# A change to a kernel

A Trainium2 kernel in raw Bass. Each change is traced through the code before it is run; then its result is given, and at the end why.

## The inputs

From the reference program:

~~~python
D_MODEL = 1024
BATCH = 1
SEQ = 256
DEPTH = 2
CHUNK = 64
Q_BLOCK = 128
ROPE_THETA = 500000.0
HEAD_DIM = 64
MLA_HEADS = 8
DIFF_HEADS = 4
FOX_HEADS = 4
D_MIX = (MLA_HEADS + DIFF_HEADS + FOX_HEADS) * HEAD_DIM
MLA_Q_RANK = 384
MLA_KV_RANK = 256
MLA_NOPE = 64
MLA_ROPE = 32
MLA_V = HEAD_DIM
DIFF_QK = HEAD_DIM // 2
DIFF_V = HEAD_DIM
DIFF_ROT = DIFF_QK // 4
DIFF_W = DIFF_HEADS * HEAD_DIM
FOX_W = FOX_HEADS * HEAD_DIM
IN_SPLITS = (MLA_Q_RANK, MLA_KV_RANK, MLA_ROPE,
             DIFF_W, DIFF_W, DIFF_W,
             FOX_W, FOX_W, FOX_W, FOX_HEADS)
IN_COLS = MLA_Q_RANK + MLA_KV_RANK + MLA_ROPE + 3 * DIFF_W + 3 * FOX_W + FOX_HEADS
N_EXPERTS = 16
N_GROUPS = 4
GROUP_SIZE = N_EXPERTS // N_GROUPS
TOP_K = 2
D_EXPERT = 512
DEEPNORM_ALPHA = (2 * DEPTH) ** 0.25
DEEPNORM_BETA = (8 * DEPTH) ** -0.25
LN_EPS = 1e-5
RMS_EPS = 1e-6
NEG_INF = -1e30
F32 = jnp.float32
DEPTH_2 = 1
QBLK = 128
EPS = 1e-6
REC_HEADS = 4
REC_DK = 128
REC_DV = 128
ATT_HEADS = 8
def setup_inputs(seed=0):
    out = dict(first_inputs(seed))
    for name, value in second_inputs(seed + 1).items():
        if name != "x":
            out[name + "_2"] = value
    return out
def setup_inputs(seed=0):
    import zlib
    import numpy as np
    out = dict(_drawn_inputs(seed))
    spreads = {}
    factors = {'mla_q_norm_g': 8.0,
     'mla_kv_norm_g': 3.451,
     'diff_lam_k1': 3.684,
     'diff_subln_g': 2.792,
     'norm1_g_2': 3.137,
     'norm2_g_2': 5.682,
     'lb_logits_2': 6.311,
     'rec_out_g_2': 8.0,
     'q_norm_g_2': 8.0,
     'k_norm_g_2': 8.0,
     'idx_k_norm_g_2': 3.944,
     'idx_k_norm_b_2': 5.08,
     'attn_out_g_2': 8.0,
     'b_rg_2': 6.687,
     'b_re_2': 8.0}
    for name, (base, spread) in spreads.items():
        noise = np.random.default_rng([zlib.crc32(name.encode()), seed]).standard_normal(out[name].shape)
        drawn = base * np.exp(spread * noise) if base else spread * noise
        out[name] = jnp.asarray(drawn.astype(out[name].dtype))
    for name, factor in factors.items():
        out[name] = (out[name] * factor).astype(out[name].dtype)
    return out
~~~

## The kernel

This version passes the check below. Parts that the changes do not touch are left out, as marked.

~~~python
from contextlib import ExitStack, contextmanager
import math
import numpy as np
import concourse.bass as bass
from concourse import mybir
F32 = mybir.dt.float32
I32 = mybir.dt.int32
U32 = mybir.dt.uint32
ALU = mybir.AluOpType
ACT = mybir.ActivationFunctionType
AX = mybir.AxisListType.X
P = 128
SEQ = 256
TILES = SEQ // P
D = 1024
DC = D // P
DEPTH = 2
HEADS = 8
CHUNK = 64
NEG = -1e30
MLA_Q, MLA_KV, MLA_ROPE, MLA_NOPE = 384, 256, 32, 64
MLA_QK = MLA_NOPE + MLA_ROPE
DIFF_QK, DIFF_ROT, DIFF_HEADS = 32, 8, 4
FOX_HEADS = 4
HD = 64
# ... lines 26 to 31 left out
BUCKETS = 32
# ... lines 33 to 37 left out
CAP = 64
SLOT = 4096
SLOTS = 6
BANKS, BANK = 8, 512
TAB = {}
# ... lines 43 to 72 left out
    pair = (s // (2 * size) == t // (2 * size)) & (s // size % 2 == 0) & (t // size % 2 == 1)
# ... lines 74 to 80 left out
SCRATCH = {"mod": (6 * D,), "bias_rows": (HEADS * P * 2 * SEQ + 2 * SEQ,)}
def bucket_table():
    rel = np.arange(-(SEQ - 1), SEQ)
# ... lines 84 to 119 left out
    def send(self, eng, pairs):
        for dst, src in pairs:
            eng.dma_start(dst, src).then_inc(self.sem, 16)
        self.sent += len(pairs)
    def arrive(self, eng):
        eng.wait_ge(self.sem, 16 * self.sent)
def build(nc, a, scratch, outs, stop=None):
    ctx = ExitStack()
    with ctx:
        def sb(name, shape, dt=F32):
            return ctx.enter_context(nc.sbuf_tensor(name, shape, dt))
# ... lines 131 to 139 left out
        small = sb("small", [P, 512])
        index = sb("index", [P, 16], U32)
        crowded = sb("crowded", [P, 1], I32)
        ps = ctx.enter_context(nc.psum_tensor("ps", [P, BANKS, BANK], F32))
# ... lines 144 to 146 left out
        ident, upto, before, ones = (table(x) for x in ("ident", "upto", "before", "ones"))
# ... lines 148 to 189 left out
        small_loads = Small(ctx.enter_context(nc.semaphore("small_loads")))
# ... lines 191 to 193 left out
        def stage(*names):
            with ExitStack() as s:
                sems = [s.enter_context(nc.semaphore(x)) for x in names]
                with nc.Block(no_gpsimd_drain=True) as block:
                    yield sems, block
                for x in sems:
                    nc.sync.sem_clear(x)
        class Chain:
            def __init__(self, eng, sem):
                self.eng, self.sem, self.n = eng, sem, 0
            def __call__(self, ins):
                ins.then_inc(self.sem, 1)
                self.n += 1
                self.eng.wait_ge(self.sem, self.n)
        V, S, G, T = nc.vector, nc.scalar, nc.gpsimd, nc.tensor
        def bc(x, dims, at):
            return x.unsqueeze(at).broadcast_to(tuple(dims))
# ... lines 211 to 233 left out
                def _(act):
                    for b in range(0, banks, 2):
                        copy(act, b, act_copied, lambda o, i: S.activation(o, i, ACT.Copy))
                @block.vector
                def _(dve):
                    for b in range(1, banks, 2):
                        copy(dve, b, dve_copied, V.tensor_copy)
        def project_stage(xT, chunks, jobs, sync=None):
            with stage("group_done", "act_copied", "dve_copied") as ((group_done, act_copied, dve_copied), block):
                copied = (act_copied, dve_copied)
# ... lines 244 to 253 left out
                def _(sp):
                    ring.feed(sp, ring.used)
                    if sync is not None:
                        sync(sp)
                @block.tensor
                def _(pe):
                    for i, (u, lo, width, _) in enumerate(jobs):
                        w = ring.view(u, chunks)
                        pe.wait_ge(ring.landed[u % SLOTS], ring.landings(u))
                        for t in range(TILES):
                            if i >= BANKS // 2:
                                pe.wait_ge(copied[t], i - BANKS // 2 + 1)
                            for c in range(chunks):
                                last = T.matmul(ps[:, (TILES * i + t) % BANKS, 0:width],
# ... lines 268 to 270 left out
                            last.then_inc(sem, by)
                def copy(eng, t, op):
                    for i, (_, _, width, dst) in enumerate(jobs):
                        sem, value, _ = signals[i, t]
                        eng.wait_ge(sem, value)
                        op(dst(t), ps[:, (TILES * i + t) % BANKS, 0:width]).then_inc(copied[t], 1)
                @block.scalar
                def _(act):
                    copy(act, 0, lambda o, i: S.activation(o, i, ACT.Copy))
                @block.vector
# ... lines 281 to 287 stand in the diff
                    link = Chain(dve, chain)
                    for t in range(TILES):
# ... lines 290 to 405 stand in the diff
            link(V.tensor_copy(pos, positions_i[:, :]))
            turns = small[:, 96:176].rearrange("p (t c f) -> p t c f", t=TILES, c=2)
            a0, n0 = TAB["freq_mla"][0], (MLA_ROPE + DIFF_ROT) // 2
# ... lines 409 to 415 left out
            for t in range(TILES):
# ... lines 417 to 422 left out
                z = ang[:, t, 0, :]
                link(V.tensor_scalar(z, x, math.pi / 2, None, ALU.add))
# ... lines 425 to 441 stand in the diff
        router_w = par[:, 4948:5076].rearrange("p (c e) -> p c e", c=DC)
        cond, cond_silu = par[:, 5076:5084], par[:, 5084:5092]
        def par_at(names, name):
            at, n = names[name]
# ... lines 446 to 455 left out
        with stage("start", "cond_done") as ((start, cond_done), block):
            @block.sync
            def _(sp):
                sp.dma_start(h[:, :, :], a["x"][0].rearrange("(t p) n -> p t n", p=P)).then_inc(start, 16)
                sp.dma_start(tab[:, :], a["tab"]).then_inc(start, 16)
                ring.feed(sp, 0)
                sp.wait_ge(start, 80)
            @block.scalar
            def _(act):
                for dst, src in norm_pairs("ln1", a["ln_in_g"], a["ln_in_b"]):
                    act.dma_start(dst, src).then_inc(start, 16)
                with nc.allow_non_contiguous_dma("256 positions"):
                    act.dma_start(positions_i[:, :], a["positions"].rearrange("o (t p) -> p (o t)", p=P))\
                        .then_inc(start, 16)
            @block.gpsimd
            def _(pool):
                with nc.allow_non_contiguous_dma("1024 elements"):
                    pool_loads.send(pool, layer_pairs(0) + [
                        (cond, a["c_2"].rearrange("o (c p) -> p (o c)", p=P)),
                        (router_w, a["router_w"].rearrange("(c p) e -> p c e", p=P))])
# ... lines 476 to 479 left out
            def _(sp):
                pool_loads.arrive(sp)
            @block.scalar
            def _(act):
                S.activation(trig[:, :, :, :], ang, ACT.Sin).then_inc(sines, 1)
# ... lines 485 to 487 left out
                def _(sp):
                    sp.dma_start(outs[0].rearrange("(t p) n -> p t n", p=P), h[:, :, :]).then_inc(store, 16)
                    sp.wait_ge(store, 16)
# ... lines 491 to 572 left out
        def experts_stage(first, tokens, pairs):
# ... lines 574 to 592 left out
            with stage(*names) as (sems, block):
# ... lines 594 to 599 left out
                def _(pool):
                    pool_loads.send(pool, pairs)
                    pool_loads.arrive(pool)
# ... lines 603 to 733 left out
                def _(dve):
# ... lines 735 to 752 left out
                    with dve.Else():
# ... lines 754 to 759 left out
                        with dve.Fori(0, PAIRS) as i:
# ... lines 761 to 765 left out
                            dve.wait_ge(turned, i + 1)
                            V.tensor_copy(selT, ps[:, 7, 0:SEQ]).then_inc(selT_done, 1)
# ... lines 768 to 771 left out
                            dve.wait_ge(unit_used, i * SLOTS + (first + 6))
# ... lines 773 to 779 left out
        def turn_h(sync=None):
            turn_stage(lambda t, c: h[:, t, c * P:(c + 1) * P], DC, P, hT, sync)
# ... lines 782 to 788 stand in the diff
            return mix
        def modulation_stage(units, part):
            n = len(units)
            assert ring.used == units[0]
            first, ring.used = units[0], ring.after(units[-1])
            row = par[0:1, 0:n * 512]
            partial = par[:, 2 * D:4 * D].rearrange("p (i n) -> p i n", i=n)
            names = ("cond_done", "copied", "summed", "added")
            with stage(*names) as ((cond_done, copied, summed, added), block):
                @block.sync
                def _(sp):
                    ring.feed(sp, ring.used)
# ... lines 801 to 807 stand in the diff
                    for i, u in enumerate(units):
                        w = ring.view(u, DC)
                        pe.wait_ge(landed[u % SLOTS], ring.landings(u))
                        for c in range(DC):
                            g = c % 4
                            last = T.matmul(ps[32 * g:32 * g + 32, i, :], cond_silu[:, c:c + 1]
                                            .broadcast_to((P, 32)), w[:, c, :], start=c < 4, stop=c >= 4)
                        last.then_inc(unit_used, ring.after(u) - u)
                    for i in range(n):
                        pe.wait_ge(copied, i + 1)
                        T.matmul(ps[0:1, 4 + i, :], table("quarters"), partial[:, i, :], start=True, stop=True)\
                            .then_inc(summed, 1)
                @block.scalar
                def _(act):
                    S.activation(cond_silu, cond, ACT.Silu).then_inc(cond_done, 1)
                    for i, u in enumerate(units):
                        act.wait_ge(unit_used, ring.after(u))
                        S.activation(partial[:, i, :], ps[:, i, :], ACT.Copy).then_inc(copied, 1)
                @block.vector
                def _(dve):
                    for i in range(n):
                        dve.wait_ge(summed, i + 1)
                        x = row[:, 512 * i:512 * (i + 1)]
                        V.tensor_tensor(x, x, ps[0:1, 4 + i, :], ALU.add).then_inc(added, 1)
        def ada_pair(part):
            return [(par[0:1, 0:2048], a["b_ada_2"][0:1, 2048 * part:2048 * (part + 1)])]
# ... lines 834 to 837 left out
        p2 = lambda name: par_at(PAR2, name)
        mod_in = region(10 * D, 2, D)
# ... lines 840 to 850 left out
        for l in range(DEPTH):
# ... lines 852 to 858 left out
            base = TILES * IN1
            kv = region(base, TILES, HEADS, 128)
            qT, kT = region(base + 2048, HEADS, SEQ), region(base + 4096, HEADS, SEQ)
            prob, probT = region(base + 6144, HEADS, SEQ), region(base + 8192, TILES * HEADS, P)
# ... lines 863 to 868 left out
            q96 = region(base + 6144, TILES, HEADS, MLA_QK)
# ... lines 870 to 874 left out
            project_stage(cT[:, 3:5, :], 2, [(ukv, o, 512, lambda t, o=o: kv_flat[:, t, o:o + 512])
# ... lines 876 to 905 stand in the diff
            turn_stage(lambda t, i: z[:, t, d0 + 32 * i:d0 + 32 * i + 32], HEADS, DIFF_QK, qT)
            turn_stage(lambda t, i: z[:, t, d0 + 256 + 32 * i:d0 + 256 + 32 * i + 32], HEADS, DIFF_QK, kT,
                       send_ada(1))
            lam = small[:, 500:501]
            with stage("chain", "asked", "answered") as ((chain, asked, answered), block):
# ... lines 911 to 913 left out
                def _(dve):
                    link = Chain(dve, chain)
                    link(V.tensor_tensor(w, lams[:, :, 0, :], lams[:, :, 1, :], ALU.mult))
                    V.tensor_reduce(small[:, 192:194], w, AX, ALU.add).then_inc(asked, 1)
                    dve.wait_ge(answered, 1)
                    link(V.tensor_tensor(small[:, 196:197], small[:, 194:195], small[:, 195:196], ALU.subtract))
                    link(V.tensor_scalar(lam, small[:, 196:197], lam_init, None, ALU.add))
                @block.scalar
# ... lines 922 to 934 stand in the diff
            if ada:
                modulation_stage(ada[4:8], 1)
            rms_stage([(out8[:, t, 8:12, :], out8[:, t, 8:12, :], 1e-6, [bc(p1("sub_g"), (P, 4, HD), 1)])
                       for t in range(TILES)], region(base, 2048))
# ... lines 939 to 944 left out
            fox = region(base, TILES, FOX_HEADS, SEQ)
# ... lines 946 to 961 left out
                def _(act):
                    act.wait_ge(asked, 1)
                    S.activation(e, n, ACT.Exp).then_inc(answered, 1)
                    act.wait_ge(answered, 1)
                    S.activation(e, e, ACT.Ln, bias=1.0).then_inc(answered, 1)
            with stage("summed", "chain") as ((summed, chain), block):
                @block.tensor
                def _(pe):
                    T.matmul(ps[:, 0, 0:4], upto, log_f[:, 0, :], start=True, stop=True)
                    T.matmul(ps[:, 1, 0:4], ones, log_f[:, 0, :], start=True, stop=False)
                    T.matmul(ps[:, 1, 0:4], upto, log_f[:, 1, :], start=False, stop=True).then_inc(summed, 1)
                    for i in range(FOX_HEADS):
                        f = [log_f[:, t, i:i + 1].broadcast_to((P, P)) for t in range(TILES)]
                        row = ps[:, 2 + i, :]
                        T.matmul(row[:, 0:P], f[0], upto, start=True, stop=True)
                        T.matmul(row[:, P:SEQ], f[0], ones, start=True, stop=False)
                        T.matmul(row[:, P:SEQ], f[1], upto, start=False, stop=True).then_inc(summed, 1)
                @block.vector
                def _(dve):
                    link = Chain(dve, chain)
                    dve.wait_ge(summed, 1)
                    link(V.tensor_copy(cum, ps[:, 0:2, 0:4]))
                    for i in range(FOX_HEADS):
                        dve.wait_ge(summed, i + 2)
                        for t in range(TILES):
                            link(V.tensor_scalar(fox[:, t, i, :], ps[:, 2 + i, 0:SEQ], -1.0, cum[:, t, i:i + 1],
                                                 ALU.mult, ALU.add))
# ... lines 989 to 996 stand in the diff
            layer_norm_stage(1e-5, p1("ln1_g"), p1("ln1_b"), mix)
# ... lines 998 to 1002 left out
            with stage("scores") as ((scores,), block):
                @block.scalar
                def _(act):
                    S.activation(small[:, 0:32].rearrange("p (t e) -> p t e", t=TILES), ps[:, 0:2, 0:16],
                                 ACT.Sigmoid).then_inc(scores, 1)
# ... lines 1008 to 1014 left out
                return
# ... lines 1016 to 1031 stand in the diff
        project_stage(hT, DC, [(u, 0, min(512, IN2 - 512 * i), lambda t, i=i: z[:, t, 512 * i:min(512 * i + 512, IN2)])
                               for i, u in enumerate(plan2["in"])],
                      lambda sp: (small_loads.send(sp, [(logits[:, i, :], every(a["lb_logits_2"][i], 512))
                                                        for i in range(2)]), small_loads.arrive(sp)))
# ... lines 1036 to 1040 left out
        with stage("chain", "asked", "answered") as ((chain, asked, answered), block):
            @block.scalar
            def _(act):
                S.activation(k_rows, z[:, :, 512:1024], ACT.Sigmoid).then_inc(answered, 1)
                act.wait_ge(asked, 1)
                S.activation(logits, logits, ACT.Exp).then_inc(answered, 1)
                S.activation(z[:, :, 0:512], z[:, :, 0:512], ACT.Silu).then_inc(answered, 1)
                act.wait_ge(asked, 3)
                S.activation(z[:, :, 512:1024], z[:, :, 512:1024], ACT.Ln).then_inc(answered, 1)
# ... lines 1050 to 1066 left out
        for i in range(REC_HEADS):
            names = ("spanned", "grown", "spread_done", "paired", "chain", "masked", "summed")
            with stage(*names) as ((spanned, grown, spread_done, paired, chain, masked, summed), block):
                qT, kT = recT[:, 0, i, :], recT[:, 1, i, :]
# ... lines 1071 to 1132 left out
            def _(act):
                S.activation(z[:, :, 1536:2048], z[:, :, 1536:2048], ACT.Silu).then_inc(gated, 1)
# ... lines 1135 to 1140 left out
        buckets, rel = p2("buckets")[0:BUCKETS], p2("rel")[0:BUCKETS]
        with stage("spread_rows", "copied_rows", "stored") as ((spread_rows, copied_rows, stored), block):
            @block.tensor
            def _(pe):
                for i in range(HEADS):
                    T.matmul(ps[:, i, :], rel[:, i:i + 1].broadcast_to((BUCKETS, P)), buckets,
                             start=True, stop=True).then_inc(spread_rows, 1)
            @block.scalar
            def _(act):
                for i in range(HEADS):
                    act.wait_ge(spread_rows, i + 1)
                    S.activation(bias_rows[:, i, :], ps[:, i, :], ACT.Copy).then_inc(copied_rows, 1)
# ... lines 1153 to 1186 left out
            def _(act):
                act.wait_ge(moment, 1)
                S.activation(small[:, 22:24], small[:, 20:22], ACT.Sqrt).then_inc(rooted, 1)
        turn_stage(lambda t, i: z[:, t, 3584 + HD * i:3584 + HD * (i + 1)], HEADS, HD, iqT)
        turn_stage(lambda t, i: z[:, t, 4096:4160], 1, HD, ikT)
        with stage("scored", "chain") as ((scored, chain), block):
            @block.tensor
            def _(pe):
                for t in range(TILES):
                    for i in range(HEADS):
                        last = T.matmul(ps[:, 4 * t + i // 2, (i % 2) * SEQ:(i % 2 + 1) * SEQ],
                                        iqT[0:HD, i, t * P:(t + 1) * P], ikT[0:HD, 0, :], start=True, stop=True)
                    last.then_inc(scored, 1)
            @block.vector
            def _(dve):
                link = Chain(dve, chain)
                weighed = region(z_n + 2048, HEADS, SEQ)
                best = small[:, 0:8]
                for t in range(TILES):
                    dve.wait_ge(scored, t + 1)
# ... lines 1207 to 1210 left out
                    link(V.tensor_tensor(work[:, t, :], work[:, t, :], masks["chunk_mask"][:, t, :], ALU.add))
# ... lines 1212 to 1215 left out
                    bias = z[:, t, 0:HEADS * SEQ].rearrange("p (h k) -> p h k", k=SEQ)
                    link(V.tensor_tensor(bias, bias, bc(work[:, t, :], (P, HEADS, SEQ), 1), ALU.add))
        qT, kT, prob = (region(z_n + 2048 * i, HEADS, SEQ) for i in range(3))
        probT = room.rearrange("p (j q) -> p j q", q=P)
# ... lines 1220 to 1227 stand in the diff
            vector_stage(lambda link: link(V.tensor_copy(h[:, :, :], mixed)))
            finish_here()
            return
        norm_g, shift, scale = (region((4 + i) * D, D) for i in range(3))
# ... lines 1232 to 1236 left out
        def add_gated(gate, rows):
            def program(link):
                for t in range(TILES):
                    link(V.tensor_tensor(rows[:, t, :], rows[:, t, :], gate, ALU.mult))
                    link(V.tensor_tensor(h[:, t, :], h[:, t, :], rows[:, t, :], ALU.add))
# ... lines 1242 to 1248 stand in the diff
            base = 288
            @block.scalar
            def _(act):
                for t in range(TILES):
                    act.wait_ge(asked, 2 * t + 1)
                    S.activation(small[:, 24:28], small[:, 20:24], ACT.Exp).then_inc(answered, 1)
                    act.wait_ge(asked, 2 * t + 2)
                    S.activation(small[:, 29:30], small[:, 28:29], ACT.Exp).then_inc(answered, 1)
# ... lines 1257 to 1292 left out
    for name, value in given.items():
        value = _np.ascontiguousarray(value)
# ... lines 1295 to 1298 left out
    scratch = {n: nc.dram_tensor(f"scratch_{n}", s, F32, kind="Internal").ap() for n, s in SCRATCH.items()}
# ... lines 1300 to 1302 left out
~~~

## The check

Each version is built for the chip and then run in the instruction-level simulator with its race detector on. The run must end, and the outputs must be finite and agree with the reference within bounds. A version can fail by a data race, a semaphore race, a deadlock, NaN or inf, wrong values, a read of memory that it has not written, or a refusal by the build. The simulator fills memory that was never written with NaN and refuses most reads of bytes that still belong to an earlier tile. The race detector takes semaphore waits and drains, with what follows from them, as order. Queue order serves between TensorE's matmuls and transposes, except in the row-tile case below; on another engine it does not order a compute instruction's write after an earlier compute instruction's read, whatever the distance. It also counts as data races, when nothing orders them, two engines on one PSUM bank and 32-partition quadrant, reads included; two matmuls from different row tiles of one tiling mode into one bank and quadrant; and two Pool instructions in which different Q7 cores both read or both write the same 16 partitions, the cores being counted from each operand's start partition. A wait on an engine's compute instruction covers its earlier compute instructions. Most reads of SBUF or PSUM bytes last written under another tensor's name are refused, padding included.

## Change 1, to the kernel above

~~~diff
--- before.py
+++ after.py
@@ -281,7 +281,8 @@
                 def _(dve):
                     copy(dve, 1, V.tensor_copy)
         def layer_norm_stage(eps, gain, bias, mix=None):
-            with stage("chain", "rooted", "moment") as ((chain, rooted, moment), block):
+            names = ("chain", "rooted", "moment", "offset", "normed", "scaled")
+            with stage(*names) as ((chain, rooted, moment, offset, normed, scaled), block):
                 stats, mv = small[:, 0:24].rearrange("p (t s) -> p t s", t=TILES), small[:, 24:28]
                 @block.vector
                 def _(dve):
@@ -290,116 +291,176 @@
                         if mix is not None:
                             link(V.scalar_tensor_tensor(h[:, t, :], h[:, t, :], ALPHA, mix[:, t, :],
                                                         ALU.mult, ALU.add))
-                        for j in range(2):
-                            link(V.bn_stats(stats[:, t, 6 * j:6 * j + 6], h[:, t, 512 * j:512 * j + 512]))
+                        V.bn_stats(stats[:, t, 0:6], h[:, t, 0:512])
+                        link(V.bn_stats(stats[:, t, 6:12], h[:, t, 512:1024]))
                         link(V.bn_aggr(mv[:, 2 * t:2 * t + 2], stats[:, t, :]))
-                    V.tensor_scalar(small[:, 28:30], mv[:, 1:4:2], eps, None, ALU.add).then_inc(moment, 1)
-                    dve.wait_ge(rooted, 1)
-                    link(V.reciprocal(small[:, 32:34], small[:, 30:32]))
-                    for t in range(TILES):
-                        link(V.tensor_scalar(h[:, t, :], h[:, t, :], mv[:, 2 * t:2 * t + 1],
-                                             small[:, 32 + t:33 + t], ALU.subtract, ALU.mult))
-                        link(V.tensor_tensor(h[:, t, :], h[:, t, :], gain, ALU.mult))
-                        link(V.tensor_tensor(h[:, t, :], h[:, t, :], bias, ALU.add))
+                        V.tensor_scalar(small[:, 28 + t:29 + t], mv[:, 2 * t + 1:2 * t + 2], eps, None, ALU.add)\
+                            .then_inc(moment, 1)
+                    for t in range(TILES):
+                        dve.wait_ge(rooted, t + 1)
+                        link(V.reciprocal(small[:, 32 + t:33 + t], small[:, 30 + t:31 + t]))
+                        V.scalar_tensor_tensor(small[:, 34 + t:35 + t], mv[:, 2 * t:2 * t + 1], -1.0,
+                                               small[:, 32 + t:33 + t], ALU.mult, ALU.mult).then_inc(offset, 1)
+                    dve.wait_ge(normed, 1)
+                    link(V.tensor_tensor(h[:, 0, :], h[:, 0, :], gain, ALU.mult))
+                    link(V.tensor_tensor(h[:, 0, :], h[:, 0, :], bias, ALU.add))
                 @block.scalar
                 def _(act):
-                    act.wait_ge(moment, 1)
-                    S.activation(small[:, 30:32], small[:, 28:30], ACT.Sqrt).then_inc(rooted, 1)
+                    for t in range(TILES):
+                        act.wait_ge(moment, t + 1)
+                        S.activation(small[:, 30 + t:31 + t], small[:, 28 + t:29 + t], ACT.Sqrt).then_inc(rooted, 1)
+                    for t in range(TILES):
+                        act.wait_ge(offset, t + 1)
+                        S.activation(h[:, t, :], h[:, t, :], ACT.Identity, bias=small[:, 34 + t:35 + t],
+                                     scale=small[:, 32 + t:33 + t]).then_inc(normed, 1)
+                @block.gpsimd
+                def _(pool):
+                    pool.wait_ge(normed, 2)
+                    G.tensor_tensor(h[:, 1, :], h[:, 1, :], gain, ALU.mult).then_inc(scaled, 1)
+                    pool.wait_ge(scaled, 1)
+                    G.tensor_tensor(h[:, 1, :], h[:, 1, :], bias, ALU.add).then_inc(scaled, 1)
+                    pool.wait_ge(scaled, 2)
         def rms_stage(jobs, squares):
             with stage("chain", "rooted", "moment") as ((chain, rooted, moment), block):
+                at, places = 0, []
+                for x, *_ in jobs:
+                    places.append(slice(at, at + x.shape[1]))
+                    at += x.shape[1]
+                total = at
+                assert total <= 80
+                sums, means, roots, scales = (small[:, 80 * i:80 * i + total] for i in range(4))
                 @block.vector
                 def _(dve):
                     link = Chain(dve, chain)
-                    for i, (x, out, eps, factors) in enumerate(jobs):
-                        g, w = x.shape[1], x.shape[2]
-                        sq = squares[:, 0:g * w].rearrange("p (g w) -> p g w", g=g)
+                    for (x, out, eps, factors), g in zip(jobs, places):
+                        n, w = x.shape[1], x.shape[2]
+                        sq = squares[:, 0:n * w].rearrange("p (g w) -> p g w", g=n)
                         link(V.tensor_tensor(sq, x, x, ALU.mult))
-                        link(V.tensor_reduce(small[:, 0:g], sq, AX, ALU.add))
-                        V.tensor_scalar(small[:, 32:32 + g], small[:, 0:g], 1.0 / w, eps, ALU.mult, ALU.add)\
+                        link(V.tensor_reduce(sums[:, g], sq, AX, ALU.add))
+                        V.tensor_scalar(means[:, g], sums[:, g], 1.0 / w, eps, ALU.mult, ALU.add)\
                             .then_inc(moment, 1)
-                        dve.wait_ge(rooted, i + 1)
-                        link(V.reciprocal(small[:, 96:96 + g], small[:, 64:64 + g]))
-                        link(V.tensor_tensor(out, x, bc(small[:, 96:96 + g], (P, g, w), 2), ALU.mult))
+                    dve.wait_ge(rooted, 1)
+                    link(V.reciprocal(scales, roots))
+                    for (x, out, eps, factors), g in zip(jobs, places):
+                        n, w = x.shape[1], x.shape[2]
+                        if n == 1:
+                            link(V.scalar_tensor_tensor(out[:, 0], x[:, 0], scales[:, g], factors[0][:, 0],
+                                                        ALU.mult, ALU.mult))
+                            continue
+                        link(V.tensor_tensor(out, x, bc(scales[:, g], (P, n, w), 2), ALU.mult))
                         for f in factors:
                             link(V.tensor_tensor(out, out, f, ALU.mult))
                 @block.scalar
                 def _(act):
-                    for i, (x, *_) in enumerate(jobs):
-                        g = x.shape[1]
-                        act.wait_ge(moment, i + 1)
-                        S.activation(small[:, 64:64 + g], small[:, 32:32 + g], ACT.Sqrt).then_inc(rooted, 1)
+                    act.wait_ge(moment, len(jobs))
+                    S.activation(roots, means, ACT.Sqrt).then_inc(rooted, 1)
         def attend_stage(heads, dh, qT, kT, value, scale, bias, out, prob, probT, combine=None, sync=None):
-            mx, total = small[:, 0:heads], small[:, 8:8 + heads]
+            items = [(t, g) for t in range(TILES) for g in range(heads // 4)]
+            last_item = len(items)
+            weights = [prob[:, 4 * i:4 * i + 4, :] for i in range(2)]
+            weightsT = [probT[:, 8 * i:8 * i + 8, :] for i in range(2)]
+            less_max = [small[:, 4 * i:4 * i + 4] for i in range(2)]
+            total = [small[:, 8 + 4 * i:12 + 4 * i] for i in range(2)]
             names = ("scored", "chain", "ready", "weighed", "turned", "copied", "mixed_v", "written")
             with stage(*names) as ((scored, chain, ready, weighed, turned, copied, mixed_v, written), block):
                 if sync is not None:
                     block.sync(sync)
-                def scores(t):
-                    return ps[:, 4 * t:4 * t + heads // 2, :].rearrange("p b (j k) -> p (b j) k", j=2)
-                def turned_p(t):
-                    return ps[:, 4 * t:4 * t + (t + 1) * heads // 4, :].rearrange(
-                        "p b (h q) -> p (b h) q", q=P)
-                def result(t):
-                    return ps[:, 2 + t, 0:heads * HD].rearrange("p (h d) -> p h d", h=heads)
+                def scores(k):
+                    return ps[:, 2 * (k % 2):2 * (k % 2) + 2, :].rearrange("p b (j k) -> p (b j) k", j=2)
+                turned_p = ps[:, 4:6, :].rearrange("p b (h q) -> p (b h) q", q=P)
+                def result(k):
+                    return ps[:, 6 + k % 2, 0:4 * HD].rearrange("p (h d) -> p h d", h=4)
                 @block.tensor
                 def _(pe):
-                    for t in range(TILES):
+                    def score(k):
+                        t, g = items[k]
                         keys = (t + 1) * P
-                        for i in range(heads):
-                            last = T.matmul(scores(t)[:, i, 0:keys], qT[0:dh, i, t * P:(t + 1) * P],
-                                            kT[0:dh, i, 0:keys], start=True, stop=True)
+                        if k >= 2:
+                            pe.wait_ge(ready, k - 1)
+                        for i in range(4):
+                            last = T.matmul(scores(k)[:, i, 0:keys], qT[0:dh, 4 * g + i, t * P:(t + 1) * P],
+                                            kT[0:dh, 4 * g + i, 0:keys], start=True, stop=True)
                         last.then_inc(scored, 1)
-                    for t in range(TILES):
-                        pe.wait_ge(weighed, t + 1)
+                    score(0)
+                    score(1)
+                    for k, (t, g) in enumerate(items):
+                        pe.wait_ge(weighed, 4 * k + 4)
+                        if k:
+                            pe.wait_ge(copied, k)
                         for j in range(t + 1):
-                            for i in range(heads):
-                                last = T.transpose(turned_p(t)[:, j * heads + i, :],
-                                                   prob[:, i, j * P:(j + 1) * P], ident)
+                            for i in range(4):
+                                last = T.transpose(turned_p[:, 4 * j + i, :],
+                                                   weights[k % 2][:, i, j * P:(j + 1) * P], ident)
                         last.then_inc(turned, 1)
-                        pe.wait_ge(copied, t + 1)
-                        for i in range(heads):
+                        if k + 2 < last_item:
+                            score(k + 2)
+                        pe.wait_ge(copied, k + 1)
+                        if k >= 2:
+                            pe.wait_ge(written, k - 1)
+                        for i in range(4):
                             for j in range(t + 1):
-                                last = T.matmul(result(t)[:, i, :], probT[:, j * heads + i, :], value(j, i),
-                                                start=j == 0, stop=j == t)
+                                last = T.matmul(result(k)[:, i, :], weightsT[k % 2][:, 4 * j + i, :],
+                                                value(j, 4 * g + i), start=j == 0, stop=j == t)
                         last.then_inc(mixed_v, 1)
                 @block.scalar
                 def _(act):
-                    for t in range(TILES):
+                    def weigh(k):
+                        t, _ = items[k]
+                        act.wait_ge(ready, k + 1)
+                        if k >= 2:
+                            act.wait_ge(written, k - 1)
+                        for i in range(4):
+                            x = weights[k % 2][:, i, 0:(t + 1) * P]
+                            S.activation(x, x, ACT.Exp, bias=less_max[k % 2][:, i:i + 1],
+                                         accum_out=total[k % 2][:, i:i + 1]).then_inc(weighed, 1)
+                    weigh(0)
+                    for k, (t, _) in enumerate(items):
+                        if k + 1 < last_item:
+                            weigh(k + 1)
+                        act.wait_ge(turned, k + 1)
+                        if k >= 2:
+                            act.wait_ge(mixed_v, k - 1)
+                        n = 4 * (t + 1)
+                        S.activation(weightsT[k % 2][:, 0:n, :], turned_p[:, 0:n, :], ACT.Copy).then_inc(copied, 1)
+                @block.vector
+                def _(dve):
+                    link = Chain(dve, chain)
+                    def prepare(k):
+                        t, g = items[k]
                         keys = (t + 1) * P
-                        act.wait_ge(ready, t + 1)
-                        S.activation(prob[:, 0:heads, 0:keys], prob[:, 0:heads, 0:keys], ACT.Exp)\
-                            .then_inc(weighed, 1)
-                        act.wait_ge(turned, t + 1)
-                        if t:
-                            act.wait_ge(mixed_v, t)
-                        n = (t + 1) * heads
-                        S.activation(probT[:, 0:n, :], turned_p(t), ACT.Copy).then_inc(copied, 1)
-                @block.vector
-                def _(dve):
-                    link = Chain(dve, chain)
-                    for t in range(TILES):
-                        keys = (t + 1) * P
-                        s = prob[:, 0:heads, 0:keys]
-                        dve.wait_ge(scored, t + 1)
-                        if t:
-                            dve.wait_ge(turned, t)
-                        link(V.scalar_tensor_tensor(s, scores(t)[:, :, 0:keys], scale, bias(t, keys),
+                        s = weights[k % 2][:, :, 0:keys]
+                        dve.wait_ge(scored, k + 1)
+                        if k >= 2:
+                            dve.wait_ge(turned, k - 1)
+                        link(V.scalar_tensor_tensor(s, scores(k)[:, :, 0:keys], scale, bias(t, g, keys),
                                                     ALU.mult, ALU.add))
-                        link(V.tensor_reduce(mx, s, AX, ALU.max))
-                        V.tensor_tensor(s, s, bc(mx, (P, heads, keys), 2), ALU.subtract).then_inc(ready, 1)
-                        dve.wait_ge(weighed, t + 1)
-                        link(V.tensor_reduce(total, s, AX, ALU.add))
-                        link(V.reciprocal(total, total))
-                        dve.wait_ge(mixed_v, t + 1)
+                        V.tensor_reduce(less_max[k % 2], s, AX, ALU.max, negate=True).then_inc(ready, 1)
+                    prepare(0)
+                    prepare(1)
+                    for k, (t, g) in enumerate(items):
+                        if k + 2 < last_item:
+                            prepare(k + 2)
+                        dve.wait_ge(weighed, 4 * k + 4)
+                        link(V.reciprocal(total[k % 2], total[k % 2]))
+                        dve.wait_ge(mixed_v, k + 1)
                         if combine is None:
-                            link(V.tensor_tensor(out(t), result(t), bc(total, (P, heads, HD), 2), ALU.mult))
+                            last = V.tensor_tensor(out(t, g), result(k), bc(total[k % 2], (P, 4, HD), 2), ALU.mult)
                         else:
-                            combine(link, t, result(t), total)
+                            last = combine(link, t, g, result(k), total[k % 2])
+                        last.then_inc(written, 1)
         def vector_stage(program):
             with stage("chain") as ((chain,), block):
                 @block.vector
                 def _(dve):
                     program(Chain(dve, chain))
+        def two_tiles_stage(program):
+            with stage("dve_chain", "pool_chain") as ((dve_chain, pool_chain), block):
+                @block.vector
+                def _(dve):
+                    program(V, Chain(dve, dve_chain), 0)
+                @block.gpsimd
+                def _(pool):
+                    program(G, Chain(pool, pool_chain), 1)
         ang = small[:, 16:96].rearrange("p (t c f) -> p t c f", t=TILES, c=2)
         def trig_program(link):
             pos = small[:, 0:TILES]
@@ -425,17 +486,17 @@
                 link(V.tensor_scalar(y, z, math.pi, -two_pi, ALU.is_gt, ALU.mult))
                 link(V.tensor_tensor(z, z, y, ALU.add))
                 link(V.tensor_scalar(ang[:, t, :, :], ang[:, t, :, :], 3.1415925, -3.1415925, ALU.min, ALU.max))
-        def rope(link, x, heads, width, t, first, n, tmp):
+        def rope(on, link, x, heads, t, first, n, tmp):
             cos = bc(trig[:, t, 0, first:first + n], (P, heads, n), 1)
             sin = bc(trig[:, t, 1, first:first + n], (P, heads, n), 1)
             x1, x2 = x[:, :, 0:n], x[:, :, n:2 * n]
             y = tmp[:, 0:4 * heads * n].rearrange("p (i h n) -> p i h n", i=4, h=heads)
-            link(V.tensor_tensor(y[:, 0], x1, cos, ALU.mult))
-            link(V.tensor_tensor(y[:, 1], x2, sin, ALU.mult))
-            link(V.tensor_tensor(y[:, 2], x2, cos, ALU.mult))
-            link(V.tensor_tensor(y[:, 3], x1, sin, ALU.mult))
-            link(V.tensor_tensor(x1, y[:, 0], y[:, 1], ALU.subtract))
-            link(V.tensor_tensor(x2, y[:, 2], y[:, 3], ALU.add))
+            on.tensor_tensor(y[:, 0], x1, cos, ALU.mult)
+            on.tensor_tensor(y[:, 1], x2, sin, ALU.mult)
+            on.tensor_tensor(y[:, 2], x2, cos, ALU.mult)
+            link(on.tensor_tensor(y[:, 3], x1, sin, ALU.mult))
+            on.tensor_tensor(x1, y[:, 0], y[:, 1], ALU.subtract)
+            link(on.tensor_tensor(x2, y[:, 2], y[:, 3], ALU.add))
         PAR1 = {"ln1_g": (0, D), "ln1_b": (D, D), "ln2_g": (2 * D, D), "ln2_b": (3 * D, D), "q_g": (4096, 384),
                 "kv_g": (4480, 256), "sub_g": (4736, 64), "fox_b": (4800, 4), "lam": (4804, 128),
                 "router_b": (4932, 16)}
@@ -782,7 +843,7 @@
         def output_stage(units, pairs):
             oT = region(TILES * D, DC, SEQ)
             turn_stage(lambda t, c: mixed[:, t, c * P:(c + 1) * P], DC, P, oT,
-                       lambda sp: small_loads.send(sp, pairs))
+                       lambda sp: (small_loads.arrive(sp), small_loads.send(sp, pairs)))
             mix = region(0, TILES, D)
             project_stage(oT, DC, [(u, 0, 512, lambda t, i=i: mix[:, t, i * 512:(i + 1) * 512])
                                    for i, u in enumerate(units)], small_loads.arrive)
@@ -801,7 +862,6 @@
                     sp.wait_ge(added, n)
                     small_loads.send(sp, [(scratch["mod"][part * n * 512:(part + 1) * n * 512]
                                            .rearrange("(o n) -> o n", o=1), row)])
-                    small_loads.arrive(sp)
                 @block.tensor
                 def _(pe):
                     pe.wait_ge(cond_done, 1)
@@ -876,30 +936,28 @@
                                              for o in (0, 512)])
             k96 = region(base + 8192, TILES, HEADS, MLA_QK)
             tmp = region(base + 2048, 2048)
-            def rope_program(link):
+            def rope_program(on, link, t):
                 r0 = MLA_Q + MLA_KV
-                for t in range(TILES):
-                    rope(link, q96[:, t, :, MLA_NOPE:], HEADS, MLA_QK, t, 0, MLA_ROPE // 2, tmp)
-                    rope(link, z[:, t, r0:r0 + MLA_ROPE].unsqueeze(1), 1, MLA_ROPE, t, 0, MLA_ROPE // 2, tmp)
-                    link(V.tensor_copy(k96[:, t, :, 0:MLA_NOPE], kv[:, t, :, 0:MLA_NOPE]))
-                    link(V.tensor_copy(k96[:, t, :, MLA_NOPE:],
-                                       bc(z[:, t, r0:r0 + MLA_ROPE], (P, HEADS, MLA_ROPE), 1)))
-                    d0 = r0 + MLA_ROPE
-                    for o in (d0, d0 + 256):
-                        rope(link, z[:, t, o:o + 256].rearrange("p (h d) -> p h d", h=8), 8, DIFF_QK, t,
-                             MLA_ROPE // 2, DIFF_ROT // 2, tmp)
-            vector_stage(rope_program)
+                mine = tmp[:, 1024 * t:1024 * (t + 1)]
+                rope(on, link, q96[:, t, :, MLA_NOPE:], HEADS, t, 0, MLA_ROPE // 2, mine[:, 0:512])
+                rope(on, link, z[:, t, r0:r0 + MLA_ROPE].unsqueeze(1), 1, t, 0, MLA_ROPE // 2, mine[:, 512:576])
+                on.tensor_copy(k96[:, t, :, 0:MLA_NOPE], kv[:, t, :, 0:MLA_NOPE])
+                on.tensor_copy(k96[:, t, :, MLA_NOPE:], bc(z[:, t, r0:r0 + MLA_ROPE], (P, HEADS, MLA_ROPE), 1))
+                d0 = r0 + MLA_ROPE
+                rope(on, link, z[:, t, d0:d0 + 512].rearrange("p (h d) -> p h d", h=16), 16, t, MLA_ROPE // 2,
+                     DIFF_ROT // 2, mine[:, 576:832])
+            two_tiles_stage(rope_program)
             turn_stage(lambda t, i: q96[:, t, i, :], HEADS, MLA_QK, qT)
             ada = plan[l]["ada"]
             def send_ada(part):
-                return (lambda sp: small_loads.send(sp, ada_pair(part))) if ada else None
+                return (lambda sp: (small_loads.arrive(sp), small_loads.send(sp, ada_pair(part)))) if ada else None
             turn_stage(lambda t, i: k96[:, t, i, :], HEADS, MLA_QK, kT, send_ada(0))
             out8 = mixed.rearrange("p t (h d) -> p t h d", d=HD)
             masks = {n: table(n).rearrange("p (t k) -> p t k", t=TILES) for n in ("chunk_mask", "causal_mask")}
-            def chunk_bias(t, keys):
-                return bc(masks["chunk_mask"][:, t, 0:keys], (P, HEADS, keys), 1)
+            def chunk_bias(t, g, keys):
+                return bc(masks["chunk_mask"][:, t, 0:keys], (P, 4, keys), 1)
             attend_stage(HEADS, MLA_QK, qT, kT, lambda j, i: kv[:, j, i, MLA_NOPE:], MLA_QK ** -0.5, chunk_bias,
-                         lambda t: out8[:, t, 0:8, :], prob, probT, sync=small_loads.arrive)
+                         lambda t, g: out8[:, t, 4 * g:4 * g + 4, :], prob, probT, sync=small_loads.arrive)
             if ada:
                 modulation_stage(ada[0:4], 0)
             d0 = MLA_Q + MLA_KV + MLA_ROPE
@@ -922,13 +980,13 @@
                 def _(act):
                     act.wait_ge(asked, 1)
                     S.activation(small[:, 194:196], small[:, 192:194], ACT.Exp).then_inc(answered, 1)
-            def diff_combine(link, t, res, total):
-                both = region(base, HEADS, HD)
-                link(V.tensor_tensor(both, res, bc(total, (P, HEADS, HD), 2), ALU.mult))
+            def diff_combine(link, t, g, res, total):
+                both = region(base, 4, HD)
+                link(V.tensor_tensor(both, res, bc(total, (P, 4, HD), 2), ALU.mult))
                 pair = both.rearrange("p (h j) d -> p h j d", j=2)
-                odd = region(base + 512, DIFF_HEADS, HD)
+                odd = region(base + 512, 2, HD)
                 link(V.tensor_scalar(odd, pair[:, :, 1, :], lam, None, ALU.mult))
-                link(V.tensor_tensor(out8[:, t, 8:12, :], pair[:, :, 0, :], odd, ALU.subtract))
+                return V.tensor_tensor(out8[:, t, 8 + 2 * g:10 + 2 * g, :], pair[:, :, 0, :], odd, ALU.subtract)
             attend_stage(HEADS, DIFF_QK, qT, kT,
                          lambda j, i: z[:, j, d0 + 512 + (i // 2) * HD:d0 + 512 + (i // 2 + 1) * HD],
                          DIFF_QK ** -0.5, chunk_bias, None, prob, probT, diff_combine, small_loads.arrive)
@@ -989,8 +1047,8 @@
                             link(V.tensor_tensor(fox[:, t, i, :], fox[:, t, i, :], masks["causal_mask"][:, t, :],
                                                  ALU.add))
             attend_stage(FOX_HEADS, HD, qT, kT, lambda j, i: z[:, j, f0 + 512 + HD * i:f0 + 512 + HD * (i + 1)],
-                         HD ** -0.5, lambda t, keys: fox[:, t, :, 0:keys],
-                         lambda t: out8[:, t, 12:16, :], prob, probT, sync=small_loads.arrive)
+                         HD ** -0.5, lambda t, g, keys: fox[:, t, :, 0:keys],
+                         lambda t, g: out8[:, t, 12:16, :], prob, probT, sync=small_loads.arrive)
             if ada:
                 modulation_stage(ada[8:12], 2)
             mix = output_stage(plan[l]["out"], norm_pairs("ln1", a["ln1_g"][l], a["ln1_b"][l]))
@@ -1016,16 +1074,38 @@
         plan2 = plan[DEPTH]
         room = p2("room")
         z_n = TILES * IN2
-        def modulated_stage(gain, scale, shift, out, squares):
-            rms_stage([(h[:, t, :].unsqueeze(1), out[:, t, :].unsqueeze(1), 1e-6, [gain.unsqueeze(1)])
-                       for t in range(TILES)], squares)
-            def modulate(link):
-                for t in range(TILES):
-                    link(V.scalar_tensor_tensor(squares[:, 0:D], scale, 1.0, out[:, t, :], ALU.add, ALU.mult))
-                    link(V.tensor_tensor(out[:, t, :], squares[:, 0:D], shift, ALU.add))
-            vector_stage(modulate)
+        def modulated_stage(gain, scale, shift, out, squares, sync=None):
+            names = ("chain", "summed", "moment", "rooted", "pool_chain")
+            with stage(*names) as ((chain, summed, moment, rooted, pool_chain), block):
+                sums, means, roots, scales = (small[:, 2 * i:2 * i + 2] for i in range(4))
+                if sync is not None:
+                    sync(block)
+                @block.scalar
+                def _(act):
+                    for t in range(TILES):
+                        S.activation(squares[:, t, :], h[:, t, :], ACT.Square, accum_out=sums[:, t:t + 1])\
+                            .then_inc(summed, 1)
+                    act.wait_ge(moment, 1)
+                    S.activation(roots, means, ACT.Sqrt).then_inc(rooted, 1)
+                @block.vector
+                def _(dve):
+                    link = Chain(dve, chain)
+                    link(V.scalar_tensor_tensor(scale, scale, 1.0, gain, ALU.add, ALU.mult))
+                    dve.wait_ge(summed, TILES)
+                    V.tensor_scalar(means, sums, 1.0 / D, 1e-6, ALU.mult, ALU.add).then_inc(moment, 1)
+                    dve.wait_ge(rooted, 1)
+                    link(V.reciprocal(scales, roots))
+                    for t in range(TILES):
+                        link(V.scalar_tensor_tensor(out[:, t, :], h[:, t, :], scales[:, t:t + 1], scale,
+                                                    ALU.mult, ALU.mult))
+                    link(V.tensor_tensor(out[:, 0, :], out[:, 0, :], shift, ALU.add))
+                @block.gpsimd
+                def _(pool):
+                    pool.wait_ge(chain, 4)
+                    G.tensor_tensor(out[:, 1, :], out[:, 1, :], shift, ALU.add).then_inc(pool_chain, 1)
+                    pool.wait_ge(pool_chain, 1)
         u_rows = region(6 * D, TILES, D)
-        modulated_stage(p2("norm_g"), mod_in[:, 1], mod_in[:, 0], u_rows, region(8 * D, TILES * D))
+        modulated_stage(p2("norm_g"), mod_in[:, 1], mod_in[:, 0], u_rows, region(8 * D, TILES, D))
         turn_stage(lambda t, c: u_rows[:, t, c * P:(c + 1) * P], DC, P, hT)
         z = region(0, TILES, IN2)
         logits = region(z_n + 4096, 2, 512)
@@ -1220,8 +1300,9 @@
         turn_stage(lambda t, i: z[:, t, 2048 + HD * i:2048 + HD * (i + 1)], HEADS, HD, qT)
         turn_stage(lambda t, i: z[:, t, 2560 + HD * i:2560 + HD * (i + 1)], HEADS, HD, kT)
         attend_stage(HEADS, HD, qT, kT, lambda j, i: z[:, j, 3072 + HD * i:3072 + HD * (i + 1)], HD ** -0.5,
-                     lambda t, keys: z[:, t, 0:HEADS * SEQ].rearrange("p (h k) -> p h k", k=SEQ)[:, :, 0:keys],
-                     lambda t: out8[:, t, 8:16, :], prob, probT)
+                     lambda t, g, keys: z[:, t, 0:HEADS * SEQ].rearrange("p (h k) -> p h k", k=SEQ)
+                     [:, 4 * g:4 * g + 4, 0:keys],
+                     lambda t, g: out8[:, t, 8 + 4 * g:12 + 4 * g, :], prob, probT)
         rms_stage([(out8[:, t, 8:16, :], out8[:, t, 8:16, :], 1e-6,
                     [p2("att_g").rearrange("p (h d) -> p h d", d=HD)]) for t in range(TILES)], region(z_n, 2048))
         if stop in ("mixed2",):
@@ -1242,7 +1323,7 @@
             vector_stage(program)
         moe_rows = region(8 * D, TILES, D)
         add_gated(p2("gate"), mix)
-        modulated_stage(norm_g, scale, shift, moe_rows, region(12 * D, TILES * D))
+        modulated_stage(norm_g, scale, shift, moe_rows, region(12 * D, TILES, D))
         turn_stage(lambda t, c: moe_rows[:, t, c * P:(c + 1) * P], DC, P, hT)
         router_stage(rw, 20)
         with stage("chain", "asked", "answered") as ((chain, asked, answered), block):
~~~

### Trace

1. Hunks in order.
- `layer_norm_stage`: semaphores `offset`, `normed`, `scaled`; ACT normalises `h`, DVE finishes tile 0, Pool tile 1; `small[:, 28:36]`.
- `rms_stage`: one Sqrt for all jobs; `small` columns 80*i up to 320.
- `attend_stage`: items of four heads, halves of `prob`/`probT`, banks 0-3 scores, 4-5 transposes, 6-7 results; ACT `accum_out`.
- `two_tiles_stage`, and `rope` with fewer links and 16 heads at once.
- `output_stage`, `send_ada`, `modulation_stage`: the `arrive` moves to just before the next send.
- Bias, out and `diff_combine` signatures gain `g`.
- `modulated_stage`: ACT Square sums, DVE, Pool for tile 1; `squares` becomes `[P, 2, D]`.

2. Layer norm, DVE side. `V.bn_stats(stats[:, t, 0:6]...)` has no link, but the second one does, and a wait on it covers the first. `bn_aggr` is linked before `tensor_scalar` reads `mv`. ACT needs `moment` >= t+1, one increment per tile: 1, 2. DVE waits `rooted` t+1, reciprocal is linked, then `offset` rises. Columns: 24:28 mv, 28:30, 30:32, 32:34, 34:36, all disjoint. The value is -mean*rstd, and Identity gives h*rstd - mean*rstd, which is correct.

3. Can ACT overwrite `h` under a reader? The last reader is `bn_stats`, linked before the `offset` increment. Tile 0 of DVE waits `normed` 1 and tile 1 on Pool waits 2; two increments exist. Pool's second operation waits `scaled` 1 and its end waits 2, which matters since `no_gpsimd_drain=True`. All operands are SBUF, starting at partition 0, so cores match their own partitions. Tiles 0 and 1 are disjoint, and gain and bias are only read.

4. `rms_stage`: does job 2 overwrite `sq` too early? The reduce is linked, so no. Means of all jobs precede `moment` = len(jobs), one increment per job. ACT writes `roots`, and reciprocal waits `rooted` 1. `total <= 80` is asserted, so the four strips never meet. For n == 1, `factors[0][:, 0]` needs a `[P, 1, w]` factor and only one. The MLA jobs are in left-out lines, so their factor shapes cannot be confirmed. `lam` sits at column 500, outside 0:320; its temporaries at 192:197 are finished before the later rms. Printed later uses of `small` rewrite what they read.

5. Attention, shapes. Eight heads give items (0,0),(0,1),(1,0),(1,1). Four heads by 256 fp32 is 1024, two banks. `turned_p` has eight slots of 128 in banks 4-5; a result is 256 columns in one bank. `probT` has 16 slots, `weightsT` takes 0:8 and 8:16. For Fox, `items` has two entries and `prob[:, 4:8]` still exists in the eight-head region.

6. Attention, waits, by hand for 8 heads. PE: score 0, score 1. DVE: prepare 0 and 1, `ready` 2. ACT: weigh 0 gives `weighed` 4; in loop k=0 weigh 1 gives 8. PE k=0: transposes, `turned` 1, score 2 waits `ready` 1, then `copied` 1, `mixed_v` 1. DVE k=0: prepare 2 needs `scored` 3 and `turned` 1, both reachable before PE stops for `copied`; `ready` 3; then `weighed` 4, `mixed_v` 1, `written` 1.
Middle trip, k=1: ACT weigh 2 needs `ready` 3 and `written` 1. PE needs `weighed` 8, `copied` 1, gives `turned` 2, score 3 under `ready` 2. DVE prepare 3 needs `scored` 4, `turned` 2, neither waiting on weigh 2. ACT then copies; `mixed_v` 2, `written` 2.
Last, k=3: PE needs `weighed` 16, `copied` 3, then `copied` 4 and `written` 2. ACT's copy needs `turned` 4 and `mixed_v` 2. Nothing is circular. With two items no third prepare or score is issued.

7. Attention, reuse. Scores banks of k are rewritten by k+2 after `ready` k+1, which follows the PSUM read. `weights` and `less_max` are rewritten in prepare k after `turned` k-1, which itself follows all four Exp of k-2. `total` is rewritten after `written` k-1. Banks 4-5 are rewritten after `copied` k, bank 6+k%2 after `written` k-1, `weightsT` after `mixed_v` k-1. DVE and ACT touch disjoint PSUM banks. Row tiles all start at partition 0. A `start=True` for head i+1 in a result bank clears bits only after head i's group has closed. The max is negated, used as Exp bias, and the four sums arrive through `accum_out`: softmax is unchanged. In-place Exp reads only 0:(t+1)*P, what prepare wrote.

8. `diff_combine`: the returned last instruction reads `both` and `odd` with no link, and the next item writes `both`. DVE queue order does not settle that. The next item's `link(V.reciprocal(...))` waits on a later DVE instruction, which covers the reader. Output heads 8+2g:10+2g match pairs of heads 4g..4g+3, and the value index uses 4g+i.

9. `two_tiles_stage`. `mine` is 1024 per engine: 4*8*16 = 512, then 64 in 512:576, then 4*16*4 = 256 in 576:832. The three unlinked products write separate planes; the fourth's link covers them before `x1` and `x2` change. The first k96 copy reads `kv`, the second a linked `z`. The last rope link covers both copies, so Pool leaves finished. The 512 columns from d0 are exactly the former two blocks. DVE holds t=0, Pool t=1, every buffer indexed by t.

10. The removed `arrive` in `modulation_stage`: the store reads `par[0:1, 0:2048]` in flight. Who writes those bytes next? Part 0: `send_ada(1)`, now arriving first. Part 2: `output_stage`, whose lambda arrives before ln1 loads. Part 1: the Fox lines that send part 2 are left out; if through `send_ada`, they arrive too. DVE's next write of `row` lies behind attention's `small_loads.arrive`. A first arrival with nothing sent waits for 0, which is already met. Since `arrive` demands the full total, shared counting is not ambiguous. `scratch["mod"]` is complete after output_stage.

11. `modulated_stage`. Chain: scale product 1, reciprocal 2, tile rows 3 and 4, shift add 5. Pool's `chain` >= 4 therefore means row 1 is written. `summed` 2, `moment` 1, `rooted` 1 each have their increments. Result h*rstd*(1+scale)*gain + shift equals the former. First call: out 6D-8D, squares 8D-10D, mod_in 10D-12D. Second: rows 8D-10D, squares 12D-14D, scale at 6D, none overlapping; the extent equals the old one. `scale` is spoiled, yet no printed later line reads it. Pool waits `pool_chain` 1 at the end.

12. Weighing: every printed hazard has a wait. Riskiest is the in-flight store of `row`, closed by `(small_loads.arrive(sp), small_loads.send(sp, ada_pair(part)))`, and next the `both` reuse, closed by the linked reciprocal. Residual doubt lies in unseen rms factor shapes and unseen users of `small`. The forecast is a run that ends with matching values.

Verdict before the run: it passes the check (chance of passing: 85 in 100).

### Result

The version passed the check.

## Why change 1 passed

A near version failed with a semaphore race:

~~~text
SemaphoreRace: SP (I-164) clears semaphore 116:scaled from 2 to 0 but is not ordered after these increments of it, which may then land after it:
  Pool (I-141) (incremented it to 2)
~~~

From that version to this one:

~~~diff
--- before.py
+++ after.py
@@ -320,4 +320,5 @@
                     pool.wait_ge(scaled, 1)
                     G.tensor_tensor(h[:, 1, :], h[:, 1, :], bias, ALU.add).then_inc(scaled, 1)
+                    pool.wait_ge(scaled, 2)
         def rms_stage(jobs, squares):
             with stage("chain", "rooted", "moment") as ((chain, rooted, moment), block):
@@ -1103,18 +1104,5 @@
                     pool.wait_ge(chain, 4)
                     G.tensor_tensor(out[:, 1, :], out[:, 1, :], shift, ALU.add).then_inc(pool_chain, 1)
-        def biases(block):
-            buckets, rel = p2("buckets")[0:BUCKETS], p2("rel")[0:BUCKETS]
-            row = p2("room")[0:HEADS, 0:2 * SEQ]
-            @block.tensor
-            def _(pe):
-                T.matmul(ps[0:HEADS, 0, :], rel, buckets, start=True, stop=True).then_inc(bias_done, 1)
-            @block.sync
-            def _(sp):
-                sp.wait_ge(bias_done, 2)
-                small_loads.send(sp, [(scratch["bias"], row)])
-                small_loads.arrive(sp)
-            @block.gpsimd
-            def _(pool):
-                pass
+                    pool.wait_ge(pool_chain, 1)
         u_rows = region(6 * D, TILES, D)
         modulated_stage(p2("norm_g"), mod_in[:, 1], mod_in[:, 0], u_rows, region(8 * D, TILES, D))
~~~

The Pool engine's new work has a completion risk at the end of a stage. `stage` opens `nc.Block(no_gpsimd_drain=True)` and then runs `nc.sync.sem_clear(x)` for each semaphore. Nothing printed there makes SP wait for Pool's last instruction.

In `layer_norm_stage`, Pool's second `G.tensor_tensor(...)` raises `scaled` to 2. Without a later Pool wait, the clear can come before that increment lands. The near version's message says exactly this: SP (I-164) clears `scaled` from 2 to 0, unordered after Pool (I-141). The only edit in that function is the added `pool.wait_ge(scaled, 2)`, which holds Pool's program until the instruction has completed.

`modulated_stage` had the same shape. Its Pool instruction raises `pool_chain` to 1, and the near version had no wait after it. It likely carried the same fault; the message names only `scaled`, so that is not run. The passing version adds `pool.wait_ge(pool_chain, 1)`. In `two_tiles_stage`, each program ends in a `link`, which waits on its own last increment.

The deciding rule comes from the message together with the code's no-drain block: a clear must be ordered after every earlier increment of the semaphore. The removed `biases` function is not called in any printed line.

On a chip. No chip run of this version is shown, and a pass in the simulator leaves that open.

The trace in hindsight. The forecast was right. Step 3 decided it: it ties the final `scaled` 2 wait to `no_gpsimd_drain=True`. Step 9 finds for `two_tiles_stage` that Pool leaves finished, without naming `no_gpsimd_drain=True`, and step 11 finds the wait on `pool_chain` 1 without giving its reason. Step 12 ranks the `row` store as riskiest, while the near version's run broke at Pool's last increment. Recounted, the attention counts (`weighed` 16, `copied` 4, `written` 2), the `tmp` slices 512, 64 and 256, and `chain` 1 to 5 agree with the code. Step 4's factor shapes and step 10's Fox send rested on left-out lines; the pass settles both for this checker, along with the unseen users of `small` left open in step 12.

To carry over. When work moves to Pool inside a block built with `no_gpsimd_drain=True` whose semaphores are cleared afterwards, check, in every such stage, that Pool's last increment of a cleared semaphore is waited for inside the block or that Pool's program ends with an explicit drain.
